# Attention loop: value products and their evacuation regrouped in pairs of query blocks, with the two halves of PSUM bank 7 used in turn

A Trainium2 kernel in raw Bass, reviewed for correctness before it was run.

## The reference

~~~python
import math
import jax, jax.numpy as jnp
from jax import lax
import numpy as np
D_MODEL = 1024
BATCH = 1
SEQ = 512
DEPTH = 1
HEAD_DIM = 64
HEADS_PER_GROUP = D_MODEL // 2 // HEAD_DIM
ATTN_PATTERN = ((128, 1), (512, 4), (2048, 16))
N_ATTN_GROUPS = len(ATTN_PATTERN)
ATTN_WIDTH = HEADS_PER_GROUP * HEAD_DIM
QKV_GROUP_WIDTH = N_ATTN_GROUPS * ATTN_WIDTH
BLK = 128
SSM_WIDTH = D_MODEL // 2
SSM_GROUP = 16
SSM_GROUPS = SSM_WIDTH // SSM_GROUP
SSM_STATE = 64
DT_MIN = 1e-3
DT_MAX = 1e-1
D_FF = ((8 * D_MODEL + 3 * 256 - 1) // (3 * 256)) * 256
EPS = 1e-6
IN_COLS = 3 * QKV_GROUP_WIDTH + SSM_WIDTH + 2 * D_MODEL
SPLIT_POINTS = (QKV_GROUP_WIDTH, 2 * QKV_GROUP_WIDTH, 3 * QKV_GROUP_WIDTH,
                3 * QKV_GROUP_WIDTH + SSM_WIDTH, 3 * QKV_GROUP_WIDTH + SSM_WIDTH + D_MODEL)
kernel_name = "hybrid_gated_dilated_attn_s5_swiglu"
def rms_norm(t, gain):
    t32 = t.astype(jnp.float32)
    y = t32 * lax.rsqrt(jnp.mean(t32 * t32, axis=-1, keepdims=True) + EPS) * gain.astype(jnp.float32)
    return y.astype(t.dtype)
def head_rms_norm(t, gain):
    t32 = t.astype(jnp.float32)
    return t32 * lax.rsqrt(jnp.mean(t32 * t32, axis=-1, keepdims=True) + EPS) * gain.astype(jnp.float32)
def dilated_window_attention(q, k, v, window, dilation):
    b_, L, H, E = q.shape
    span = window // dilation
    unit = dilation * BLK
    Lp = -(-L // unit) * unit
    M = Lp // dilation
    nb = M // BLK
    def to_blocks(t):
        t = jnp.pad(t, ((0, 0), (0, Lp - L), (0, 0), (0, 0)))
        t = t.reshape(b_, M, dilation, H, E).transpose(0, 2, 3, 1, 4)
        return t.reshape(b_, dilation, H, nb, BLK, E)
    def with_prev(t):
        prev = jnp.pad(t[:, :, :, :-1], ((0, 0), (0, 0), (0, 0), (1, 0), (0, 0), (0, 0)))
        return jnp.concatenate([prev, t], axis=4)
    qb = to_blocks(q)
    kw = with_prev(to_blocks(k))
    vw = with_prev(to_blocks(v))
    s = jnp.einsum('brhnqe,brhnke->brhnqk', qb, kw) * (HEAD_DIM ** -0.5)
    qi = jnp.arange(BLK)[:, None]
    ki = jnp.arange(2 * BLK)[None, :]
    dist = BLK + qi - ki
    blk = jnp.arange(nb)[:, None, None]
    mask = (dist >= 0) & (dist <= span) & (blk * BLK + ki - BLK >= 0)
    s = jnp.where(mask, s, -jnp.inf)
    m = jnp.max(s, axis=-1, keepdims=True)
    p = jnp.exp(s - m)
    denom = jnp.sum(p, axis=-1, keepdims=True)
    o = jnp.einsum('brhnqk,brhnke->brhnqe', p, vw) / denom
    lse = (m + jnp.log(denom))[..., 0]
    o = o.reshape(b_, dilation, H, M, E).transpose(0, 3, 1, 2, 4).reshape(b_, Lp, H, E)[:, :L]
    lse = lse.reshape(b_, dilation, H, M).transpose(0, 3, 1, 2).reshape(b_, Lp, H)[:, :L]
    return o, lse
def dilated_attention(q, k, v, g_q, g_k):
    b_, L, _ = q.shape
    shape = (b_, L, N_ATTN_GROUPS, HEADS_PER_GROUP, HEAD_DIM)
    q = head_rms_norm(q.reshape(shape), g_q)
    k = head_rms_norm(k.reshape(shape), g_k)
    v = v.reshape(shape).astype(jnp.float32)
    outs, lses = [], []
    for gi, (window, dilation) in enumerate(ATTN_PATTERN):
        o, lse = dilated_window_attention(q[:, :, gi], k[:, :, gi], v[:, :, gi], window, dilation)
        outs.append(o)
        lses.append(lse)
    w = jax.nn.softmax(jnp.stack(lses, axis=0), axis=0)
    out = jnp.sum(w[..., None] * jnp.stack(outs, axis=0), axis=0)
    return out.reshape(b_, L, ATTN_WIDTH)
def _complex_linear_combine(e1, e2):
    a1r, a1i, b1r, b1i = e1
    a2r, a2i, b2r, b2i = e2
    ar = a2r * a1r - a2i * a1i
    ai = a2r * a1i + a2i * a1r
    br = a2r * b1r - a2i * b1i + b2r
    bi = a2r * b1i + a2i * b1r + b2i
    return (ar, ai, br, bi)
def s5_ssm(u, lam_re, lam_im, log_dt, b_re, b_im, c_re, c_im, d_skip):
    b_, L, _ = u.shape
    u = u.astype(jnp.float32)
    lr = lam_re.astype(jnp.float32)
    li = lam_im.astype(jnp.float32)
    dt = jnp.exp(log_dt.astype(jnp.float32))[:, None]
    mag = jnp.exp(lr * dt)
    ang = li * dt
    abar_re = mag * jnp.cos(ang)
    abar_im = mag * jnp.sin(ang)
    nr = abar_re - 1.0
    ni = abar_im
    den = lr * lr + li * li
    cr = ((nr * lr + ni * li) / den)[..., None]
    ci = ((ni * lr - nr * li) / den)[..., None]
    br = b_re.astype(jnp.float32)
    bi = b_im.astype(jnp.float32)
    bbar_re = cr * br - ci * bi
    bbar_im = cr * bi + ci * br
    ug = u.reshape(b_, L, SSM_GROUPS, SSM_GROUP)
    bu_re = jnp.einsum('blgc,gpc->lbgp', ug, bbar_re)
    bu_im = jnp.einsum('blgc,gpc->lbgp', ug, bbar_im)
    a_re = jnp.broadcast_to(abar_re[None, None], (L, 1, SSM_GROUPS, SSM_STATE))
    a_im = jnp.broadcast_to(abar_im[None, None], (L, 1, SSM_GROUPS, SSM_STATE))
    _, _, xr, xi = lax.associative_scan(_complex_linear_combine, (a_re, a_im, bu_re, bu_im), axis=0)
    y = (jnp.einsum('lbgp,gcp->blgc', xr, c_re.astype(jnp.float32))
         - jnp.einsum('lbgp,gcp->blgc', xi, c_im.astype(jnp.float32)))
    return y.reshape(b_, L, SSM_WIDTH) + d_skip.astype(jnp.float32) * u
def setup_inputs(seed: int = 0) -> dict:
    key = jax.random.key(seed)
    ks = jax.random.split(key, 24)
    f32 = jnp.float32
    def normal(k, shape, scale):
        return jax.random.normal(k, shape, f32) * scale
    n_idx = jnp.arange(SSM_STATE, dtype=f32)
    return {
        "x": normal(ks[0], (BATCH, SEQ, D_MODEL), 1.0),
        "g_mix": 1.0 + normal(ks[1], (DEPTH, D_MODEL), 0.02),
        "w_in": normal(ks[2], (DEPTH, D_MODEL, IN_COLS), D_MODEL ** -0.5),
        "g_q": 1.0 + normal(ks[3], (DEPTH, HEAD_DIM), 0.02),
        "g_k": 1.0 + normal(ks[4], (DEPTH, HEAD_DIM), 0.02),
        "w_attn_proj": normal(ks[5], (DEPTH, ATTN_WIDTH, D_MODEL), ATTN_WIDTH ** -0.5),
        "lambda_re": -0.5 + normal(ks[6], (DEPTH, SSM_GROUPS, SSM_STATE), 0.01),
        "lambda_im": math.pi * n_idx + normal(ks[7], (DEPTH, SSM_GROUPS, SSM_STATE), 0.01),
        "log_dt": jax.random.uniform(ks[8], (DEPTH, SSM_GROUPS), f32, math.log(DT_MIN), math.log(DT_MAX)),
        "b_re": normal(ks[9], (DEPTH, SSM_GROUPS, SSM_STATE, SSM_GROUP), (2 * SSM_GROUP) ** -0.5),
        "b_im": normal(ks[10], (DEPTH, SSM_GROUPS, SSM_STATE, SSM_GROUP), (2 * SSM_GROUP) ** -0.5),
        "c_re": normal(ks[11], (DEPTH, SSM_GROUPS, SSM_GROUP, SSM_STATE), (2 * SSM_STATE) ** -0.5),
        "c_im": normal(ks[12], (DEPTH, SSM_GROUPS, SSM_GROUP, SSM_STATE), (2 * SSM_STATE) ** -0.5),
        "d_skip": normal(ks[13], (DEPTH, SSM_WIDTH), 1.0),
        "w_glu_a": normal(ks[14], (DEPTH, SSM_WIDTH, D_MODEL), SSM_WIDTH ** -0.5),
        "w_glu_b": normal(ks[15], (DEPTH, SSM_WIDTH, D_MODEL), SSM_WIDTH ** -0.5),
        "w_out": normal(ks[16], (DEPTH, D_MODEL, D_MODEL), D_MODEL ** -0.5),
        "g_ffn": 1.0 + normal(ks[17], (DEPTH, D_MODEL), 0.02),
        "w_ffn_gate": normal(ks[18], (DEPTH, D_MODEL, D_FF), D_MODEL ** -0.5),
        "w_ffn_up": normal(ks[19], (DEPTH, D_MODEL, D_FF), D_MODEL ** -0.5),
        "w_ffn_down": normal(ks[20], (DEPTH, D_FF, D_MODEL), D_FF ** -0.5),
    }
def reference(x, g_mix, w_in, g_q, g_k, w_attn_proj, lambda_re, lambda_im, log_dt,
              b_re, b_im, c_re, c_im, d_skip, w_glu_a, w_glu_b, w_out,
              g_ffn, w_ffn_gate, w_ffn_up, w_ffn_down):
    for l in range(DEPTH):
        h = rms_norm(x, g_mix[l])
        z = h @ w_in[l]
        q, k, v, u, gate_a, gate_s = jnp.split(z, SPLIT_POINTS, axis=-1)
        a = dilated_attention(q, k, v, g_q[l], g_k[l]).astype(x.dtype)
        a_out = a @ w_attn_proj[l]
        y = s5_ssm(u, lambda_re[l], lambda_im[l], log_dt[l], b_re[l], b_im[l],
                   c_re[l], c_im[l], d_skip[l])
        y = jax.nn.gelu(y).astype(x.dtype)
        s_out = (y @ w_glu_a[l]) * jax.nn.sigmoid(y @ w_glu_b[l])
        mix = jax.nn.sigmoid(gate_a) * a_out + jax.nn.sigmoid(gate_s) * s_out
        x = x + mix @ w_out[l]
        h2 = rms_norm(x, g_ffn[l])
        x = x + (jax.nn.silu(h2 @ w_ffn_gate[l]) * (h2 @ w_ffn_up[l])) @ w_ffn_down[l]
    return x
_drawn_inputs = setup_inputs
def setup_inputs(seed=0):
    import zlib
    import numpy as np
    out = dict(_drawn_inputs(seed))
    spreads = {}
    factors = {'g_mix': 8.0,
     'g_q': 8.0,
     'g_k': 8.0,
     'lambda_re': 64.0,
     'lambda_im': 39.088,
     'log_dt': 39.408,
     'b_re': 55.128,
     'b_im': 56.256,
     'c_re': 55.448,
     'c_im': 55.392,
     'g_ffn': 3.942}
    for name, (base, spread) in spreads.items():
        noise = np.random.default_rng([zlib.crc32(name.encode()), seed]).standard_normal(out[name].shape)
        drawn = base * np.exp(spread * noise) if base else spread * noise
        out[name] = __import__('jax').numpy.asarray(drawn.astype(out[name].dtype))
    for name, factor in factors.items():
        out[name] = (out[name] * factor).astype(out[name].dtype)
    return out
~~~

## The kernel before

This version passed the check below.

Parts that the change does not touch are left out, as marked.

~~~python
from contextlib import ExitStack
import numpy as np
import concourse.bass as bass
from concourse import mybir
F32 = mybir.dt.float32
F32R = mybir.dt.float32r
ALU = mybir.AluOpType
ACT = mybir.ActivationFunctionType
AX_X = mybir.AxisListType.X
P = 128
SEQ = 512
DM = 1024
TB = SEQ // P
KT = DM // P
HD = 64
NPAIR = 4
AW = 512
FF = 2816
FT = FF // P
FB = FF // 256
EPS = 1e-6
NG = 32
NPR = NG // 2
CH = 16
CL = 8
NC = SEQ // CL
WRAW = 4
WSPL = 2
WARM = 13
X_PIECES = ((0, 1), (1, 2), (2, 4), (4, 6), (6, 8))
W_V0 = 0
W_U = W_V0 + 4
W_V1 = W_U + 4
W_QK = W_V1 + 4
W_V2 = W_QK + 24
W_GATE = W_V2 + 4
W_MIX = W_GATE + 16
W_OUT = W_MIX + 12
W_FFN = W_OUT + 8
FP = 3
W_DOWN = W_FFN + 4 * FP
W_END = W_DOWN + FT
TWO_PI = 6.283185307179586
# ... lines 44 to 46 left out
ROUND = 12582912.0
PI_BELOW = 3.1415925
NEG = -1.0e30
N_PARAMS = 3
PARAMS = 16 * N_PARAMS
SMALL = 3 + 2 * KT + CH + 4
def build(nc, t):
    with ExitStack() as ctx:
        sems = {}
        def sem(name):
            if name not in sems:
                sems[name] = ctx.enter_context(nc.semaphore(name))
            return sems[name]
        def sb(stack, name, shape, dt=F32):
            return stack.enter_context(nc.sbuf_tensor(name, shape, dt))
# ... lines 62 to 78 left out
        with nc.sbuf_tensor("early", [P, 34816], F32) as early:
# ... lines 80 to 131 left out
        attn_stack = ExitStack()
        o_sum = sb(attn_stack, "o_sum", [P, NPAIR * 2, SEQ])
        attn_stack.close()
        aT_hi = sb(late_stack, "aT_hi", [P, 4, SEQ], F32R)
# ... lines 136 to 144 left out
        V_AT, V_STEP = 3072, 12544
        vt = [off(V_AT + b * V_STEP, 1536).rearrange("p (g n c) -> p g n c", g=3, n=TB) for b in range(2)]
        qT = off(4608, 1536).rearrange("p (g t) -> p g t", g=3)
        kT = off(6144, 1536).rearrange("p (g t) -> p g t", g=3)
# ... lines 149 to 176 left out
        ps = ctx.enter_context(nc.psum_tensor("ps", [P, 8, 512], F32))
        z_d = nc.dram_tensor("z_d", (9, SEQ, AW), F32, kind="Internal").ap()
        u_d = nc.dram_tensor("u_d", (NG * CH, CL, NC), F32, kind="Internal").ap()
        k_d = nc.dram_tensor("k_d", (NG, CH, CL * CH), F32, kind="Internal").ap()
        y_d = nc.dram_tensor("y_d", (NG * CH, CL, NC), F32, kind="Internal").ap()
        o_d = nc.dram_tensor("o_d", (SEQ, 4 * NPAIR), F32, kind="Internal").ap()
        w_d = nc.dram_tensor("w_d", (2, 2 * NPAIR, SEQ), F32, kind="Internal").ap()
# ... lines 184 to 186 left out
        act_evac, dve_evac = sem("act_evac"), sem("dve_evac")
        misc_act, misc_dve = sem("misc_act"), sem("misc_dve")
        params_in = sem("params_in")
        xt_loaded = [sem(f"xt_loaded{n}") for n in range(TB + 1)]
# ... lines 191 to 208 left out
        k_stored, toep_in, xst_zeroed = sem("k_stored"), sem("toep_in"), sem("xst_zeroed")
        s_done, scan_step, xst_done, y_done = sem("s_done"), sem("scan_step"), sem("xst_done"), sem("y_done")
        y_stored, yT_hi_done, yT_lo_done = sem("y_stored"), sem("yT_hi_done"), sem("yT_lo_done")
        zt_qk_in, zt_v_in = sem("zt_qk_in"), sem("zt_v_in")
        qk_turned, scores_done, prob_done, prob_turned, o_done = (
            sem("qk_turned"), sem("scores_done"), sem("prob_done"), sem("prob_turned"), sem("o_done"))
        stats_done, stats_out, stats_in = sem("stats_done"), sem("stats_out"), sem("stats_in")
        cmb_dve, cmb_act, shares_done, shares_turned, shares_flat_done, shares_stored, spread_used, a_done, aT_hi_done, aT_lo_done = (
            sem("cmb_dve"), sem("cmb_act"), sem("shares_done"), sem("shares_turned"), sem("shares_flat_done"), sem("shares_stored"),
            sem("spread_used"), sem("a_done"),
            sem("aT_hi_done"), sem("aT_lo_done"))
        shares_spread = [sem(f"shares_spread{i}") for i in range(NPAIR)]
        glu_done, mix_mul, mix_done, mix_hi_done, mix_lo_done = (
            sem("glu_done"), sem("mix_mul"), sem("mix_done"), sem("mix_hi_done"), sem("mix_lo_done"))
        x1_in = sem("x1_in")
        hn_done, t_done, b_hi_done, b_lo_done = sem("hn_done"), sem("t_done"), sem("b_hi_done"), sem("b_lo_done")
        sum_done, op_hi_done, op_lo_done, op_used = sem("sum_done"), sem("op_hi_done"), sem("op_lo_done"), sem("op_used")
        p1_copied, c_steps, c_silu = sem("p1_copied"), sem("c_steps"), sem("c_silu")
        s_raw_done, s_hi_done, s_lo_done = sem("mid_done"), sem("mid_hi_done"), sem("mid_lo_done")
        down_done, out_done, out_stored = sem("down_done"), sem("out_done"), sem("out_stored")
        MA_C, MA_W1, MA_K, MA_Y = 1, 5, 6, 10
        MD_W1, MD_S = 4, 5
        MA_PAIR, MD_PAIR = 11, 15
        MA_ATT, MD_ATT = MA_Y + NPAIR * MA_PAIR, MD_S + NPAIR * MD_PAIR
        def ma_probT(u):
            return 3 + u + 1
        def md_scores(u):
            return 3 + u + 1 + max(0, (u - 2) // 2)
        def md_out(n):
            return 3 + min(8, 2 * n + 4) + n + 1
        AE_U, DE_U = 0, 4
        AE_Z, DE_Z = AE_U + 18, DE_U + 18
        AE_G, DE_G = AE_Z + 16, DE_Z + 16
        AE_GLU, DE_GLU = AE_G + 8, DE_G + 8
        DE_MIX = DE_GLU + 8
        DE_OUT = DE_MIX + 8
        BANK = (4, 5, 6, 0, 1, 2, 3)
        C_U2, C_U3, C_21, C_U4, C_22, C_11, C_12 = range(1, 8)
        BANK_READ = (0, C_U2, C_U3, C_21, C_22, C_11, C_12)
        TILE_OF = {0: 0, 3: 2, 5: 2}
        SUM_OF = {4: 1, 1: 2, 2: 3, 6: 4}
        def unit(f, p):
            return 2 * (f - FP) + p
        def op_at(i, r):
            if i >= 3:
                return (w_hi, w_lo)[r][:, (i - 3) // 2, (i - 3) % 2 * 512:(i - 3) % 2 * 512 + 512]
            return wx[r][:, i * 512:(i + 1) * 512]
        def partner(i, r):
            if i < 3:
                at = (hT_hi, hT_lo)[r][:, 2 + 2 * i:4 + 2 * i]
            else:
                at = (h2_hi, h2_lo)[r][:, 2 * (i - 3):2 * (i - 3) + 2]
            return at.rearrange("p m t -> p (m t)").rearrange("p (k t) -> p k t", k=4)
        def partner_raw(i):
            if i in (0, 5, 6):
                k, t0 = {0: (0, 0), 5: (4, 0), 6: (4, 256)}[i]
                return hn[:, k:k + 4, t0:t0 + 256]
# ... lines 266 to 273 left out
        def wait_apart(eng, *waits):
            values = [eng.to_reg(value) for _, value in waits]
            eng.wait_ge(params_in, PARAMS)
            for (s, _), value in zip(waits, values):
                eng.wait_ge(s, value)
        def store_z(eng, sec, par):
            eng.dma_start(z_d[bass.ds(sec, 1)].rearrange("s (m p) c -> p (s m) c", p=P),
                          zs[:, bass.ds(par, 1)].rearrange("p b m c -> p (b m) c")).then_inc(z_stored, 16)
        TAB = {}
        ctx.enter_context(nc.allow_non_contiguous_dma(reason="small parameters"))
        block = ctx.enter_context(nc.Block())
        def in_cols(cc):
            return lambda j, h: t["w_in"][bass.ds((2 * j + h) * P, P), bass.ds(cc * 512, 512)]
        def cols(w, c):
            return lambda j, h: w[(2 * j + h) * P:(2 * j + h + 1) * P, c * 512:(c + 1) * 512]
        @block.sync
        def _(sp):
            def load(w, j, src, slot=None):
                if not (isinstance(w, int) and w < WRAW):
                    sp.wait_ge(w_lo_done, w - WRAW + 1)
                for h in range(2):
# ... lines 295 to 335 left out
            def load_rows(sec, dst, i, done):
                src = z_d[sec][:, bass.ds(i * P, P)]
                if sec % 3 == 0:
                    sp.dma_start(dst.rearrange("p (n c) -> p n c", n=TB), src.rearrange("(n p) c -> p n c", p=P)
# ... lines 340 to 347 left out
            def load_values(i):
                for g in range(3):
                    load_rows(6 + g, late[:, bass.ds((i % 2) * V_STEP + (V_AT + g * 512), 512)], i, zt_v_in)
            sp.wait_ge(z_stored, 16 * 7)
            load_pair(0, range(4))
# ... lines 353 to 357 left out
            with sp.Fori(1, NPAIR) as i:
# ... lines 359 to 361 left out
                load(W_GATE + 4 * i + 1, 1, in_cols(i + 10))
                sp.wait_ge(o_done, 4 * i - 3)
                load_values(i)
                for j in range(2, 4):
# ... lines 366 to 381 left out
            with sp.Fori(0, FP) as f:
                for j in range(4):
                    sp.wait_ge(w_lo_done, W_FFN - WRAW + 1 + j + 4 * f)
                    for h, name in enumerate(("w_ffn_gate", "w_ffn_up")):
                        sp.dma_start(w_raw[:, j, h * 512:(h + 1) * 512].rearrange("p (k c) -> p k c", k=2),
                                     t[name][2 * j * P:(2 * j + 2) * P, bass.ds(f * 256, 256)]
                                     .rearrange("(k p) c -> p k c", p=P)).then_inc(raw_landed[j], 16)
            def blocks(f, j):
# ... lines 390 to 404 left out
            def down(j, row):
                for h in range(2):
                    sp.dma_start(w_raw[:, j, h * 512:(h + 1) * 512],
                                 t["w_ffn_down"][bass.ds(row * P, P), h * 512:(h + 1) * 512]).then_inc(raw_landed[j], 16)
            for j in (0, 2, 1, 3):
                tile_used(FB - 1, j)
# ... lines 411 to 580 left out
        def _(act):
# ... lines 582 to 677 left out
            for b in range(4):
                act.wait_ge(y_done, 1 + max(0, b - 1))
                if b < 2:
                    nc.scalar.activation(by_group[:, 0:8, b], ps[:, 4 + b].rearrange("p (q c) -> p q c", q=8),
# ... lines 682 to 685 left out
            with act.Fori(0, NPAIR // 2) as i2:
                for b in range(2):
# ... lines 688 to 692 left out
                    for u in range(9):
                        if u < 8:
                            act.wait_ge(misc_dve, MD_S + md_scores(u) + MD_PAIR * i)
                            n, h = u // 2, u % 2
                            if u >= 2:
# ... lines 698 to 710 left out
                        if u >= 1:
# ... lines 712 to 714 left out
                            if v >= 4:
                                act.wait_ge(o_done, 4 * i + v // 2 - 1)
                            nc.scalar.activation(probT[:, v % 4, k0:512], ps[:, 6, k0:512], ACT.Copy).then_inc(misc_act, 1)
                        if u in (1, 4, 7):
# ... lines 719 to 739 left out
            for i in range(NPAIR):
                for h in range(2):
                    act.dma_start(shares[h * HD:(h + 1) * HD, i],
                                  w_d[:, 2 * i + h].unsqueeze(0).to_broadcast([HD, 2, SEQ])).then_inc(shares_spread[i], 16)
            hi(w + 2, w + 2)
            act.wait_ge(glu_done, 4)
# ... lines 746 to 821 left out
            MORE = 64 * (FB - FP)
# ... lines 823 to 867 left out
        def _(dve):
            lo = subtracter(dve)
            V = nc.vector
# ... lines 871 to 962 left out
            def z_sums(c):
                dve.wait_ge(z_sq, c + 1)
                V.tensor_reduce(z_ss, zsq[:, 0:2048].rearrange("p (g e) -> p g e", e=HD), AX_X, ALU.add).then_inc(z_step, 1)
                dve.wait_ge(z_step, 2 * c + 1)
                V.tensor_scalar(z_ss, z_ss, 1.0 / HD, EPS, ALU.mult, ALU.add).then_inc(z_step, 1)
                dve.wait_ge(z_step, 2 * c + 2)
                V.reciprocal(z_r, z_ss).then_inc(z_sum, 1)
            def z_scale(c):
                zh = zs[:, bass.ds(c % 2, 1)].rearrange("p b m (g e) -> p (b m g) e", e=HD)
                wait_apart(dve, (z_root, c + 1))
                V.tensor_tensor(z_t, z_r, z_r, ALU.mult).then_inc(z_newton, 1)
# ... lines 974 to 979 left out
                dve.wait_ge(z_newton, 4 * c + 4)
                V.tensor_tensor(zh, zh, z_r.unsqueeze(2).to_broadcast([P, 32, HD]), ALU.mult).then_inc(z_scaled, 1)
            def z_chunk(c, first=False, also=(), tables=(0, 0, 0, 0)):
                lo(W_QK + 4 * c + 1, 1)
# ... lines 984 to 1001 left out
                for m in (1, 3):
                    evac_rows(zs[:, bass.ds(c % 2, 1), m].rearrange("p b c -> p (b c)"), m, W_QK + 4 * c + 3)
            z_chunk(0, True, tables=(2, 1, 2, 1))
            z_chunk(1, tables=(2, 0, 0, 1))
            dve.wait_ge(uc_loaded, 16 * CL)
            for f in (1, 3, 5, 7):
                dve.wait_ge(w1_filled, f + 1)
                V.tensor_copy(w1T[:, f // 4, f % 4 * 4:f % 4 * 4 + 4].rearrange("p q x -> p (q x)"),
                              ps[:, 4 + f % 4]).then_inc(misc_dve, 1)
            dve.wait_ge(dve_tab, n_tab[0] + 1)
            dve.wait_ge(misc_act, MA_K)
# ... lines 1013 to 1040 left out
                dve.wait_ge(k_stored, 64)
                scan(V.tensor_tensor(zr, s_re, r_re, ALU.mult), False)
                scan(V.tensor_tensor(tmp, s_im, r_im, ALU.mult))
                scan(V.tensor_tensor(zr, zr, tmp, ALU.add))
            def turn_im():
                scan(V.tensor_tensor(zi, s_im, r_re, ALU.mult), False)
                V.tensor_tensor(tmp, s_re, r_im, ALU.mult).then_inc(misc_dve, 1)
                dve.wait_ge(misc_dve, MD_S)
                dve.wait_ge(scan_step, n_scan[0])
                scan(V.tensor_tensor(zi, zi, tmp, ALU.subtract))
            def scan_re():
                scan(V.tensor_tensor_scan(yr, m8row_f, zr, 0.0, ALU.mult, ALU.add))
            def scan_im():
                scan(V.tensor_tensor_scan(yi, m8row_f, zi, 0.0, ALU.mult, ALU.add))
            def back_re():
                dve.wait_ge(xst_zeroed, 1)
                scan(V.tensor_tensor(cut_c(zr), cut_c(yr), cut_c(r_re), ALU.mult), False)
                scan(V.tensor_tensor(cut_c(tmp), cut_c(yi), cut_c(r_im), ALU.mult))
                to_states(0, scan, ALU.subtract)
            def back_im():
                scan(V.tensor_tensor(cut_c(zi), cut_c(yi), cut_c(r_re), ALU.mult), False)
                scan(V.tensor_tensor(cut_c(tmp), cut_c(yr), cut_c(r_im), ALU.mult))
                to_states(1, scan, ALU.add)
            z_chunk(4, also=(turn_re, turn_im))
            z_chunk(5, also=(scan_re, scan_im))
            z_chunk(6, also=(back_re, lambda: None, back_im))
            def add_o(i, n):
                V.tensor_copy(o_sum[:, bass.ds(2 * i, 1), n * P:(n + 1) * P].rearrange("p b t -> p (b t)"), ps[:, 7, 0:P])
                V.tensor_copy(o_sum[:, bass.ds(2 * i + 1, 1)].rearrange("p o (x y b) -> p (o b) y x", y=4, b=4)[:, n],
                              ps[:, 7, P:2 * P].rearrange("p (y x) -> p y x", y=4)).then_inc(misc_dve, 1)
            def gate_out(i, m):
                dve.wait_ge(gemm_steps, 4 * (W_GATE + 3) + m + 1 + 16 * i)
                V.tensor_tensor(gate[:, bass.ds(i * 4 + m, 1)].rearrange("p b c -> p (b c)"), ps[:, m],
                                norm_all[:, :], ALU.mult).then_inc(dve_evac, 1)
            with dve.Fori(0, NPAIR // 2) as i2:
                for b in range(2):
                    i = i2 * 2 + b
                    lo(W_GATE + 1 + 4 * i, 1)
                    for g in range(3):
                        dve.wait_ge(qk_turned, 6 * i + g + 4)
                        V.tensor_copy(kT[:, g], ps[:, 4 + (3 + g) % 4]).then_inc(misc_dve, 1)
                    for u in range(10):
                        if u < 8:
                            n, h = u // 2, u % 2
                            wait_apart(dve, (scores_done, 8 * i + u + 1),
                                       *([(prob_done, 8 * i + u - 1)] if u >= 2 else []))
                            k0 = 0 if n else P
                            V.tensor_tensor_reduce(negs[:, u % 2, k0:256], ps[:, 4 + u % 2, k0:256], masks[:, k0:256],
                                                   -1.0, 3.0e38, ALU.add, ALU.min, ost[b][:, 0, n, h, 0:1])
                            V.tensor_tensor_reduce(negs[:, u % 2, 256:512], ps[:, 4 + u % 2, 256:512], masks[:, 256:512],
                                                   -1.0, 3.0e38, ALU.add, ALU.min, ost[b][:, 1, n, h, 0:1]
                                                   ).then_inc(misc_dve, 1)
                        if u == 6:
                            wait_apart(dve, (yT_hi_done, i + 1))
                            V.tensor_tensor(yT_lo[:, bass.ds(i, 1)].rearrange("p m (c i) -> p (m c) i", i=CL),
                                            yT_raw[:, bass.ds(i, 1)].rearrange("p m (i c) -> p (m c) i", i=CL),
                                            yT_hi[:, bass.ds(i, 1)].bitcast(F32).rearrange("p m (c i) -> p (m c) i", i=CL),
                                            ALU.subtract).then_inc(yT_lo_done, 1)
                        if u >= 3 and u % 2:
                            n = (u - 3) // 2
                            dve.wait_ge(o_done, 4 * i + n + 1)
                            add_o(i, n)
                        if u == 9:
                            V.tensor_copy(stats.rearrange("p s n c -> p (s n) c")[:, :, bass.ds(4 * i, 4)],
                                          ost[b].rearrange("p s n h e -> p (s n) (h e)")).then_inc(stats_done, 1)
                        if u in (1, 4, 7):
                            lo(W_GATE + u // 3 + 2 + 4 * i, u // 3 + 2)
                        if u == 8:
                            for m in range(3):
                                gate_out(i, m)
                    gate_out(i, 3)
            n_cmb = [0]
            def step(ins, sync=True):
                n_cmb[0] += 1
                ins.then_inc(cmb_dve, 1)
                if sync:
                    dve.wait_ge(cmb_dve, n_cmb[0])
            stat = lambda s, e: (stats_nat, stats[:, 0])[1 - s].rearrange("p n (g e) -> p n g e", e=2)[:, :, :, e]
            def combine():
                dve.wait_ge(stats_in, 16)
                step(V.tensor_tensor(cmb[:, 2, 0], stat(0, 0), stat(1, 0), ALU.min))
                for s in range(2):
                    step(V.tensor_tensor(cmb[:, 0, s], cmb[:, 2, 0], stat(s, 0), ALU.subtract), s == 1)
                dve.wait_ge(cmb_act, 1)
                for s in range(2):
                    step(V.tensor_tensor(cmb[:, 3, s], cmb[:, 1, s], stat(s, 1), ALU.mult), s == 1)
                step(V.tensor_tensor(cmb[:, 2, 0], cmb[:, 3, 0], cmb[:, 3, 1], ALU.add))
                step(V.reciprocal(cmb[:, 2, 1], cmb[:, 2, 0]))
                for s in range(2):
                    ins = V.tensor_tensor(shares_nat.rearrange("p (s g n) -> p s n g", s=2, n=TB)[:, s], cmb[:, 1, s], cmb[:, 2, 1], ALU.mult)
                ins.then_inc(shares_done, 1)
            def combined(i):
                dve.wait_ge(shares_spread[i], 32)
                V.tensor_tensor(a_raw[:, i], o_sum[:, 2 * i], shares[:, i, 0], ALU.mult)
                V.tensor_tensor(a_tmp[:, i], o_sum[:, 2 * i + 1], shares[:, i, 1], ALU.mult).then_inc(spread_used, 1)
                dve.wait_ge(spread_used, i + 1)
                V.tensor_tensor(a_raw[:, i], a_raw[:, i], a_tmp[:, i], ALU.add).then_inc(a_done, 1)
# ... lines 1138 to 1201 left out
            def columns_out(f):
                for m in range(4):
                    dve.wait_ge(gemm_steps, 4 * (W_FFN + 3) + m + 1 + 16 * f)
                    out = sg[:, m] if m < 2 else s_raw[:, bass.ds(f * 2 + m - 2, 1)].rearrange("p b c -> p (b c)")
                    V.tensor_tensor(out, ps[:, m], norm_all[:, :], ALU.mult).then_inc(ffn_evac, 1)
            def gated(f):
                for m in range(2):
                    dve.wait_ge(silu_done, 2 * f + m + 1)
                    dve.wait_ge(ffn_evac, 4 * f + m + 3)
                    s_at = s_raw[:, bass.ds(f * 2 + m, 1)].rearrange("p b c -> p (b c)")
                    V.tensor_tensor(s_at, s_at, sg[:, m], ALU.mult).then_inc(s_raw_done, 1)
            def swiglu(f):
# ... lines 1214 to 1243 left out
            def merge_of(f, i):
                if i == 1:
                    dve.wait_ge(p1_copied, f - (FP - 1))
                    merged(f, C_U2, u2_f, 1, p1_f)
                elif i == 2:
                    merged(f, C_U3, u3_f, 2, u2_f, needs=C_U2)
                elif i == 3:
                    dve.wait_ge(s_raw_done, 2 * f)
                    merged(f, C_21, blk(2), 3, u3_f, ALU.subtract, needs=C_U3)
# ... lines 1253 to 1335 left out
        def _(pe):
            T = nc.tensor
# ... lines 1338 to 1376 left out
            for h in range(2):
                for k, (a, b) in enumerate(((0, 0), (1, 0), (0, 1))):
                    if k == 0:
                        pe.wait_ge(hT_hi_done, h + 1)
                        pe.wait_ge(w_hi_done if h else w_hi_first, 1)
                    elif k == 1:
                        pe.wait_ge(hT_lo_done, h + 1)
                    else:
                        pe.wait_ge(w_lo_done if h else w_lo_first, 1)
                    for m in range(4):
                        ins = T.matmul(ps[:, m], h_acts[a][:, h, m * P:(m + 1) * P], (w_hi, w_lo)[b][:, 0, h * 512:(h + 1) * 512],
                                       start=h == 0 and k == 0, stop=False)
                        if h and k == 2:
                            ins.then_inc(gemm_steps, 1)
            def rest_of_first():
# ... lines 1392 to 1425 left out
            for f in range(8):
                if f >= 4:
                    pe.wait_ge(misc_act if f % 2 == 0 else misc_dve, (MA_C if f % 2 == 0 else 0) + (f - 4) // 2 + 1)
                for x in range(4):
                    ins = T.transpose(ps[:, 4 + f % 4, x * P:(x + 1) * P],
# ... lines 1431 to 1442 left out
            pe.wait_ge(misc_act, MA_K)
            pe.wait_ge(misc_dve, MD_W1)
            for r in range(2):
                for q in range(NPR):
# ... lines 1447 to 1465 left out
            for b in (2, 3):
                for q in range(4 * b - 8, 4 * b - 4):
                    for r in range(2):
                        for c in range(2):
                            for h in range(2):
                                T.matmul(ps[64 * c:64 * c + 64, 4 + h, q * NC:(q + 1) * NC],
                                         out_rows(r, q)[64 * h:64 * h + 64, 64 * c:64 * c + 64],
                                         xst[64 * h:64 * h + 64, r, q, h], start=r == 0 and q == 0,
                                         stop=r == 1, skip_group_check=True)
                for q in range(4 * b, 4 * b + 4):
                    at = q % 4 * 2 * NC
                    for r in range(2):
                        T.matmul(ps[:, 4 + b, at:at + 2 * NC], out_rows(r, q), xst[:, r, q].rearrange("p h c -> p (h c)"),
                                 start=r == 0 and q % 4 == 0, stop=r == 1, skip_group_check=True)
            for q in range(NPR):
                ins = from_kernel(q)
                if q in (7, 11, 15):
                    ins.then_inc(y_done, 1)
            def scores(i, n):
                heads = (slice(0, 64), slice(64, 128))
                k0 = 0 if n else P
                q = slice(n * P, (n + 1) * P)
                for h in range(2):
                    if n:
                        pe.wait_ge(misc_dve, MD_S + md_scores(2 * n - 2 + h) + MD_PAIR * i)
                    T.matmul(ps[:, 4 + h, k0:256], qT[heads[h], 0, q], kT[heads[h], 0, n * P - P + k0:n * P + P],
                             start=True, stop=True)
                for g in (1, 2):
                    for h in range(2):
                        ins = T.matmul(ps[:, 4 + h, (g + 1) * P:(g + 2) * P], qT[heads[h], g, q], kT[heads[h], g, q],
                                       start=True, stop=True)
                        if g == 2:
                            ins.then_inc(scores_done, 1)
            def turn_prob(i, u):
                pe.wait_ge(prob_done, 8 * i + u + 1)
                if u:
                    pe.wait_ge(misc_act, MA_Y + ma_probT(u - 1) + MA_PAIR * i)
                for x in range(0 if u // 2 else 1, 4):
                    ins = T.transpose(ps[:, 6, x * P:(x + 1) * P], prob[:, u % 2, x * P:(x + 1) * P], ident[:, :])
                ins.then_inc(prob_turned, 1)
            def values(i, n, b):
                pe.wait_ge(misc_act, MA_Y + ma_probT(2 * n + 1) + MA_PAIR * i)
                if n == 0:
                    pe.wait_ge(zt_v_in, 16 * 9 * i + 16 * 9)
                else:
                    pe.wait_ge(misc_dve, MD_S + md_out(n - 1) + MD_PAIR * i)
                terms = ([(0, 0, n - 1)] if n else []) + [(0, 1, n), (1, 2, n), (1, 3, n)]
                for s, blk, key in terms:
                    g = (0, 0, 1, 2)[blk]
                    for h in range(2):
                        ins = T.matmul(ps[h * HD:(h + 1) * HD, 7, s * P:(s + 1) * P], vt[b][:, g, key, h * HD:(h + 1) * HD],
                                       probT[:, (2 * n + h) % 4, blk * P:(blk + 1) * P],
                                       start=blk in ((0 if n else 1), 2), stop=blk in (1, 3))
                ins.then_inc(o_done, 1)
            pe.wait_ge(act_evac, AE_Z)
            pe.wait_ge(dve_evac, DE_Z)
            with pe.Fori(0, NPAIR // 2) as i2:
                for b in range(2):
                    i = i2 * 2 + b
                    pe.wait_ge(zt_qk_in, 16 * 10 * i + 16 * 10)
                    pe.wait_ge(misc_dve, MD_S + md_scores(7) - MD_PAIR + MD_PAIR * i)
                    def gate_bank_free(m):
                        pe.wait_ge(dve_evac, DE_Z - 3 + m + 4 * i)
                    gates = columns(W_GATE + 4 * i, 4, by_feature, h_acts, gate_bank_free)
                    for s in range(6):
                        if s < 3:
                            pe.wait_ge(misc_act, MA_Y + (-3, -2, 0)[s] + MA_PAIR * i)
                        if s == 3:
                            pe.wait_ge(misc_dve, MD_S + MD_PAIR * i)
                        if s == 4:
                            for _ in range(4):
                                next(gates)
                            pe.wait_ge(zt_k_in, 16 * 8 * i + 16 * 8)
                        if s >= 4:
                            pe.wait_ge(misc_act, MA_Y + s - 3 + MA_PAIR * i)
                        for n in range(TB):
                            ins = T.transpose(ps[:, 4 + s % 4, n * P:(n + 1) * P], zt[:, s, n], ident[:, :])
                        ins.then_inc(qk_turned, 1)
                    next(gates)
                    pe.wait_ge(misc_act, MA_Y + 3 + MA_PAIR * i)
                    pe.wait_ge(misc_dve, MD_S + 3 + MD_PAIR * i)
                    for u in range(10):
                        if u < 8 and u % 2 == 0:
                            scores(i, u // 2)
                        for _ in range((1, 1, 1, 2, 1, 1, 2, 1, 0, 1)[u]):
                            next(gates)
                        if 1 <= u < 9:
                            turn_prob(i, u - 1)
                        if u >= 3 and u % 2:
                            values(i, (u - 3) // 2, b)
            def by_act(a0):
                return lambda m: pe.wait_ge(act_evac, a0 + m + 1)
            def by_dve(d0):
                return lambda m: pe.wait_ge(dve_evac, d0 + m + 1)
            pe.wait_ge(yT_lo_done, 4)
            w = W_MIX
            run(columns(w, 2, by_feature, y_acts, by_dve(DE_G - 4)))
            products_b = columns(w + 2, 2, by_feature, y_acts, by_act(AE_G))
            for _ in range(5):
                next(products_b)
            pe.wait_ge(shares_done, 1)
            pe.wait_ge(misc_act, MA_ATT)
            pe.wait_ge(misc_dve, MD_ATT)
            T.transpose(ps[0:64, 4, 0:P], shares_nat, ident[:, :]).then_inc(shares_turned, 1)
            run(products_b)
            run(columns(w + 4, 2, by_feature, y_acts, by_dve(DE_G)))
            run(columns(w + 6, 2, by_feature, y_acts, by_act(AE_G + 4)))
            for c in range(2):
                run(columns(w + 8 + 2 * c, 2, by_feature, a_acts, by_dve(DE_G + 4 + 4 * c), split_rows(aT_lo_done, 0)))
            for c in range(2):
                run(columns(W_OUT + 4 * c, 4, by_feature, h_acts, by_dve(DE_GLU + 4) if c == 0 else lambda m: None,
                            split_rows(mix_lo_done, 0), 4 * c))
            def ffn(f, j):
                w = W_FFN + j + 4 * f
                pe.wait_ge(w_lo_done, w + 1)
                for m in range(4):
                    if j == 0:
                        if isinstance(f, int):
                            pe.wait_ge(dve_evac, DE_MIX + m + 1)
                        else:
                            pe.wait_ge(ffn_evac, 4 * f - 3 + m)
                    if isinstance(f, int) and m == 0:
                        pe.wait_ge(h2_lo_done, 2 * j + 2)
                    for h in range(2):
                        for k, (a, b) in enumerate(((0, 0), (1, 0), (0, 1))):
                            at_w = m // 2 * 512 + h * 256 + m % 2 * P
                            ins = T.matmul(ps[:, m], (w_hi, w_lo)[b][:, j % WSPL, at_w:at_w + P],
                                           (h2_hi, h2_lo)[a][:, 2 * j + h, :], start=j == 0 and h == 0 and k == 0,
                                           stop=j == 3 and h == 1 and k == 2)
                    ins.then_inc(gemm_steps, 1)
            ffn(0, 0)
# ... lines 1597 to 1612 left out
            def seven(f, first=False):
                for p in range(2):
                    for i in range(7):
                        pe.wait_ge(op_lo_done, 7 * unit(f, p) + i + 1)
                        if first and p == 0:
                            pe.wait_ge(b_lo_done, i + 1)
                            if i == 3:
                                pe.wait_ge(ffn_evac, 4 * FP)
                        elif p == 0 and i == 0:
                            pe.wait_ge(p1_copied, f - FP)
                        elif p == 0:
                            pe.wait_ge(c_steps, 7 * (f - FP) - 7 + BANK_READ[i])
                        for g in range(2):
                            for h in range(2):
                                for k, (a, b) in enumerate(((0, 0), (1, 0), (0, 1))):
                                    ins = T.matmul(ps[:, BANK[i], g * 256:g * 256 + 256],
                                                   op_at(i, b)[:, h * 256 + g * P:h * 256 + g * P + P], partner(i, a)[:, 2 * p + h],
                                                   start=p == 0 and g == 0 and h == 0 and k == 0,
                                                   stop=p == 1 and h == 1 and k == 2,
                                                   skip_group_check=True)
                        ins.then_inc(op_used, 1)
# ... lines 1634 to 1636 left out
            def down(w, j, row, first, last):
                pe.wait_ge(w_lo_done, w + 1)
                pe.wait_ge(s_lo_done, row + 1)
                for x, m in enumerate((7, 4, 5, 6, 0, 1, 2, 3) if first else range(KT)):
                    if first and m == BANK[0]:
                        pe.wait_ge(p1_copied, FB - FP)
                    elif first and m != 7:
                        pe.wait_ge(c_steps, 7 * (FB - 1 - FP) + BANK_READ[BANK.index(m)])
                    for k, (a, b) in enumerate(((0, 0), (1, 0), (0, 1))):
                        ins = T.matmul(ps[:, m], (w_hi, w_lo)[b][:, j % WSPL, m * P:(m + 1) * P], h_acts[a][:, j % 2, :],
                                       start=first and k == 0, stop=last and k == 2, skip_group_check=not (first or last))
                    if last:
                        ins.then_inc(down_done, 1)
                    elif x % 2:
                        ins.then_inc(gemm_steps, 1)
            down(W_DOWN, 0, 0, True, False)
# ... lines 1653 to 1663 left out
def parameters(p):
# ... lines 1665 to 1669 left out
    eye16 = np.tile(np.eye(CH, dtype=np.float32), (P // CH, 1))
    gains = [np.tile(p[name].reshape(HD, 1), (2, 1)) for name in ("g_q", "g_k")]
# ... lines 1672 to 1676 left out
def kernel(**inputs):
# ... lines 1678 to 1683 left out
    for name, a in {**large, **parameters(inputs), **constants()}.items():
# ... lines 1685 to 1688 left out
        dram[name] = nc.dram_tensor("in_" + name, a.shape, mybir.dt.from_np(a.dtype), kind="ExternalInput").ap()
    dram["out"] = nc.dram_tensor("out_0", (DM, SEQ), F32, kind="ExternalOutput").ap()
# ... lines 1691 to 1694 left out
~~~

## The change

The change handles attention outputs two query blocks at a time. PE issues `values` for blocks 0 and 1 at step 5 and for blocks 2 and 3 at step 9. The results alternate between columns 0–255 and 256–511 of bank 7, so a product no longer waits for the block just before it to be copied out. DVE does all eight score reductions before any `add_o`, which takes copies out of the score path, and the `misc_dve` formulas are renumbered to match.

~~~diff
--- before.py
+++ after.py
@@ -232,11 +232,11 @@
         MA_ATT, MD_ATT = MA_Y + NPAIR * MA_PAIR, MD_S + NPAIR * MD_PAIR
         def ma_probT(u):
             return 3 + u + 1
         def md_scores(u):
-            return 3 + u + 1 + max(0, (u - 2) // 2)
+            return 3 + u + 1
         def md_out(n):
-            return 3 + min(8, 2 * n + 4) + n + 1
+            return 3 + 8 + n + 1
         AE_U, DE_U = 0, 4
         AE_Z, DE_Z = AE_U + 18, DE_U + 18
         AE_G, DE_G = AE_Z + 16, DE_Z + 16
         AE_GLU, DE_GLU = AE_G + 8, DE_G + 8
@@ -1064,11 +1064,11 @@
             z_chunk(4, also=(turn_re, turn_im))
             z_chunk(5, also=(scan_re, scan_im))
             z_chunk(6, also=(back_re, lambda: None, back_im))
             def add_o(i, n):
-                V.tensor_copy(o_sum[:, bass.ds(2 * i, 1), n * P:(n + 1) * P].rearrange("p b t -> p (b t)"), ps[:, 7, 0:P])
+                V.tensor_copy(o_sum[:, bass.ds(2 * i, 1), n * P:(n + 1) * P].rearrange("p b t -> p (b t)"), ps[:, 7, n % 2 * 256:n % 2 * 256 + P])
                 V.tensor_copy(o_sum[:, bass.ds(2 * i + 1, 1)].rearrange("p o (x y b) -> p (o b) y x", y=4, b=4)[:, n],
-                              ps[:, 7, P:2 * P].rearrange("p (y x) -> p y x", y=4)).then_inc(misc_dve, 1)
+                              ps[:, 7, n % 2 * 256 + P:n % 2 * 256 + 2 * P].rearrange("p (y x) -> p y x", y=4)).then_inc(misc_dve, 1)
             def gate_out(i, m):
                 dve.wait_ge(gemm_steps, 4 * (W_GATE + 3) + m + 1 + 16 * i)
                 V.tensor_tensor(gate[:, bass.ds(i * 4 + m, 1)].rearrange("p b c -> p (b c)"), ps[:, m],
                                 norm_all[:, :], ALU.mult).then_inc(dve_evac, 1)
@@ -1095,12 +1095,12 @@
                             V.tensor_tensor(yT_lo[:, bass.ds(i, 1)].rearrange("p m (c i) -> p (m c) i", i=CL),
                                             yT_raw[:, bass.ds(i, 1)].rearrange("p m (i c) -> p (m c) i", i=CL),
                                             yT_hi[:, bass.ds(i, 1)].bitcast(F32).rearrange("p m (c i) -> p (m c) i", i=CL),
                                             ALU.subtract).then_inc(yT_lo_done, 1)
-                        if u >= 3 and u % 2:
-                            n = (u - 3) // 2
-                            dve.wait_ge(o_done, 4 * i + n + 1)
-                            add_o(i, n)
+                        if u in (7, 9):
+                            for n in (u - 7, u - 6):
+                                dve.wait_ge(o_done, 4 * i + n + 1)
+                                add_o(i, n)
                         if u == 9:
                             V.tensor_copy(stats.rearrange("p s n c -> p (s n) c")[:, :, bass.ds(4 * i, 4)],
                                           ost[b].rearrange("p s n h e -> p (s n) (h e)")).then_inc(stats_done, 1)
                         if u in (1, 4, 7):
@@ -1506,15 +1506,15 @@
             def values(i, n, b):
                 pe.wait_ge(misc_act, MA_Y + ma_probT(2 * n + 1) + MA_PAIR * i)
                 if n == 0:
                     pe.wait_ge(zt_v_in, 16 * 9 * i + 16 * 9)
-                else:
-                    pe.wait_ge(misc_dve, MD_S + md_out(n - 1) + MD_PAIR * i)
+                elif n >= 2:
+                    pe.wait_ge(misc_dve, MD_S + md_out(n - 2) + MD_PAIR * i)
                 terms = ([(0, 0, n - 1)] if n else []) + [(0, 1, n), (1, 2, n), (1, 3, n)]
                 for s, blk, key in terms:
                     g = (0, 0, 1, 2)[blk]
                     for h in range(2):
-                        ins = T.matmul(ps[h * HD:(h + 1) * HD, 7, s * P:(s + 1) * P], vt[b][:, g, key, h * HD:(h + 1) * HD],
+                        ins = T.matmul(ps[h * HD:(h + 1) * HD, 7, n % 2 * 256 + s * P:n % 2 * 256 + (s + 1) * P], vt[b][:, g, key, h * HD:(h + 1) * HD],
                                        probT[:, (2 * n + h) % 4, blk * P:(blk + 1) * P],
                                        start=blk in ((0 if n else 1), 2), stop=blk in (1, 3))
                 ins.then_inc(o_done, 1)
             pe.wait_ge(act_evac, AE_Z)
@@ -1550,10 +1550,11 @@
                         for _ in range((1, 1, 1, 2, 1, 1, 2, 1, 0, 1)[u]):
                             next(gates)
                         if 1 <= u < 9:
                             turn_prob(i, u - 1)
-                        if u >= 3 and u % 2:
-                            values(i, (u - 3) // 2, b)
+                        if u in (5, 9):
+                            for n in (u // 2 - 2, u // 2 - 1):
+                                values(i, n, b)
             def by_act(a0):
                 return lambda m: pe.wait_ge(act_evac, a0 + m + 1)
             def by_dve(d0):
                 return lambda m: pe.wait_ge(dve_evac, d0 + m + 1)
~~~

## The check

The check is the build for the chip, then a run in the instruction-level simulator with its race detector on. The run must end, and the outputs must be finite and agree with the reference within bounds. The ways it can end:

A. it passes
B. a data race: two accesses to the same memory (SBUF, PSUM or DRAM) that nothing orders, a PSUM bank conflict among them
C. a semaphore race: a wait that different increments can meet, or an increment or clear that is not ordered with a wait and can change what the wait sees
D. deadlock or hang: instructions wait on each other for ever, whether the build finds the cycle, the simulator stops, or the run times out
E. NaN or inf turns up in an output or on the way
F. wrong values: finite, but they differ from the reference by more than the check allows
G. a read of memory that was never written or still holds another tile's data, or an access out of bounds
H. the build refuses the kernel: no space, an operand or instruction that the hardware rules do not allow, or a check of the builder such as low-precision accumulation
I. the chip stops the program with an error

## The review, before the run

**Counts on `misc_dve`.** Per pair, DVE gives 3 (kT) + 8 (scores) + 4 (`add_o`) = 15 = `MD_PAIR`. `add_o(0)` now follows score 7 in step 7, so `md_scores(u) = 3+u+1` gives 4..11 and `md_out(n) = 3+8+n+1` gives 12..15. Both match program order. The pair-start wait `md_scores(7) - MD_PAIR` still means the last score of the previous pair. Only DVE increments this semaphore here, in order.

**Indices.** `u//2-2, u//2-1` gives 0,1 at u=5 and 2,3 at u=9. DVE's `(u-7, u-6)` gives 0,1 and 2,3. The bank 7 slices stay within 512 columns and agree on both engines.

**probT, four slots.** ACT's copies v=4,5 wait for `o_done` 4i+1, and v=6,7 wait for 4i+2. PE issues both products at u=5 after `turn_prob(4)`, which needs only copy 3, and copy 3 has no `o_done` wait. There is no cycle and no early overwrite. In the next pair, copy 0 follows `turn_prob(0)`, which PE issues after `values(3)`.

**Deadlock.** DVE at u=7 needs `o_done` 4i+2, produced at PE u=5. That step needs score 4 and gate step 12, both available. SP's `o_done` wait of `4 * i - 3` is met later than before but still met. The vt buffer being refilled was last used two pairs back, so it is free.

**Bank 7 at pair start.** Transpose s=3 waits `MD_S + MD_PAIR * i`, so all four `add_o` of the previous pair are done. The kT copy out of bank 7 is covered by `MD_S + 3 + MD_PAIR * i` before the u loop.

**Written bits.** A `start` in one half clears the bits of the whole bank, but the other half's groups are already closed and their data stays. The h halves lie in different quadrants. Values are safe.

**Bank 7 between PE and DVE.** The halves are disjoint bytes but belong to one 2 KiB bank, and both engines touch all 128 partitions. The Trainium skill's PSUM page says that a TensorE write and a VectorE read of one bank and quadrant at once collide even on disjoint columns, so the order must hold for the bank.

- `values(1)` against `add_o(0)`: safe. DVE has waited for `scores_done` 8i+8, from `scores(3)` at PE u=6, issued after both products.
- `values(2)` against `add_o(1)`: not ordered. For i=0, PE waits for `MD_S + md_out(0)` = 5+12 = 17. `add_o(1)` is what raises the count to 18, and it reads columns 256–511 while PE may write 0–255. The other PE waits before this point (`prob_done`, `ma_probT(5)`, gate weights) do not depend on `add_o(1)`. Timing probably keeps the two apart, but no semaphore does.
- `values(3)` against `add_o(2)`: not ordered, and likely to overlap in time. `values(2)` raises `o_done` to 4i+3, which releases `add_o(2)` to read columns 0–255. PE goes straight on to `values(3)`, which writes 256–511 after waiting only for `ma_probT(7)` and `md_out(1)` = 18. That count was reached back at DVE step 7. ACT's copy 7 can run during the last gate product and `values(2)`, so PE has little reason to stall. DVE's `gate_out` 0–2 need gate steps 13–15, issued by PE u=7, so DVE is probably already waiting.

The previous `md_out(n - 1)` wait emptied the bank before each new product. `elif n >= 2` with `md_out(n - 2)` protects only the half. The other visible PSUM hand-offs are by whole bank.

**Least trusted place:** the wait in `values` for n = 2 and 3 together with the `add_o` waits. If the detector compared PSUM by bytes only, the change would pass, since the numerics are unchanged.

A 0.13, B 0.80, C 0.01, D 0.02, E 0.005, F 0.015, G 0.005, H 0.01, I 0.005

Forecast: B

## The result

The version failed with a data race.

~~~text
PsumBankConflict: PSUM bank conflict (core 0): PE WRITE(ps) and the earlier DVE READ(ps) both use PSUM bank 7, partitions 0-31, and nothing orders them: the earlier instruction is DVE instruction #213 and engine PE is only synchronized with DVE instructions through #211. Two engines may not access one 2048-byte PSUM bank within the same 32-partition quadrant at the same time, reads included and whether or not their bytes overlap (here partitions 0-127 on DVE and 0-63 on PE): the bank is one single-ported RAM per partition and the hardware does not arbitrate. On trn2 the NEFF runs to completion and NRT reports TRAINIUM_NC_ERROR_TYPE_PSUM_COLLISION (NRT_EXEC_COMPLETED_WITH_ERR, code 1004), a colliding read can return corrupted data and a colliding Activation or DVE write is mostly dropped; measured for every pairing of a PE write, an Activation read or write and a DVE read or write in one block, clean across quadrants and across banks. Order the two with a semaphore wait, or put them on different banks. (neuron-cc's scheduler fences such pairs, in a pass concourse does not run; Tile serializes the accesses to each PSUM bank.)
Prior Instruction I-3153 : DVE TensorCopy out=[dt.float32@o_sum_set:R[DVE_tmp_3158][[4096, 128], [4, 4], [16, 32]]] in=[dt.float32@ps_set+3968:[[4096, 128], [1, 128]]]  update:S[misc_dve]++1
Current Instruction I-5472 :  PE Matmult wait:S[misc_dve]>=R[PE_tmp_5469] out=[dt.float32@ps_set+3584:[[4096, 64], [1, 128]]] in=[dt.float32@late_set+9728:[[26624, 128], [1, 128]], dt.float32@late_set+3200:[[26624, 128], [1, 64]]] start_tensor_calc=True stop_tensor_calc=False tile_size=(128, 64) tile_position=(0, 0) 
Prior Instruction Traceback:
  File
~~~

## The repair

A later version passed the same check. Against the failing version:

~~~diff
--- before.py
+++ after.py
@@ -1091,20 +1091,20 @@
                                                    -1.0, 3.0e38, ALU.add, ALU.min, ost[b][:, 1, n, h, 0:1]
                                                    ).then_inc(misc_dve, 1)
                         if u == 6:
                             wait_apart(dve, (yT_hi_done, i + 1))
                             V.tensor_tensor(yT_lo[:, bass.ds(i, 1)].rearrange("p m (c i) -> p (m c) i", i=CL),
                                             yT_raw[:, bass.ds(i, 1)].rearrange("p m (i c) -> p (m c) i", i=CL),
                                             yT_hi[:, bass.ds(i, 1)].bitcast(F32).rearrange("p m (c i) -> p (m c) i", i=CL),
                                             ALU.subtract).then_inc(yT_lo_done, 1)
                         if u in (7, 9):
+                            dve.wait_ge(o_done, 4 * i + u - 5)
                             for n in (u - 7, u - 6):
-                                dve.wait_ge(o_done, 4 * i + n + 1)
                                 add_o(i, n)
                         if u == 9:
                             V.tensor_copy(stats.rearrange("p s n c -> p (s n) c")[:, :, bass.ds(4 * i, 4)],
                                           ost[b].rearrange("p s n h e -> p (s n) (h e)")).then_inc(stats_done, 1)
                         if u in (1, 4, 7):
                             lo(W_GATE + u // 3 + 2 + 4 * i, u // 3 + 2)
                         if u == 8:
                             for m in range(3):
                                 gate_out(i, m)
@@ -1502,19 +1502,19 @@
                     pe.wait_ge(misc_act, MA_Y + ma_probT(u - 1) + MA_PAIR * i)
                 for x in range(0 if u // 2 else 1, 4):
                     ins = T.transpose(ps[:, 6, x * P:(x + 1) * P], prob[:, u % 2, x * P:(x + 1) * P], ident[:, :])
                 ins.then_inc(prob_turned, 1)
             def values(i, n, b):
                 pe.wait_ge(misc_act, MA_Y + ma_probT(2 * n + 1) + MA_PAIR * i)
                 if n == 0:
                     pe.wait_ge(zt_v_in, 16 * 9 * i + 16 * 9)
                 elif n >= 2:
-                    pe.wait_ge(misc_dve, MD_S + md_out(n - 2) + MD_PAIR * i)
+                    pe.wait_ge(misc_dve, MD_S + md_out(1) + MD_PAIR * i)
                 terms = ([(0, 0, n - 1)] if n else []) + [(0, 1, n), (1, 2, n), (1, 3, n)]
                 for s, blk, key in terms:
                     g = (0, 0, 1, 2)[blk]
                     for h in range(2):
                         ins = T.matmul(ps[h * HD:(h + 1) * HD, 7, n % 2 * 256 + s * P:n % 2 * 256 + (s + 1) * P], vt[b][:, g, key, h * HD:(h + 1) * HD],
                                        probT[:, (2 * n + h) % 4, blk * P:(blk + 1) * P],
                                        start=blk in ((0 if n else 1), 2), stop=blk in (1, 3))
                 ins.then_inc(o_done, 1)
             pe.wait_ge(act_evac, AE_Z)
~~~

## Which parts matter

Each of these was run through the same check:

- only the part of the repair at lines 1100 to 1101 (from `for n in (u - 7, u - 6):`) of the failing version: failed with a data race, as before
- only the part of the repair at lines 1511 to 1511 (from `pe.wait_ge(misc_dve, MD_S + md_out(n - 2) + MD_PAIR * i)`) of the failing version: failed with a data race ("PsumBankConflict: PSUM bank conflict (core 0): DVE READ(ps) and the earlier PE WRITE(ps) both use PSUM bank 7, partitions 0-31, and nothing orders them: the earlier instruction is PE instruction #1456 and engine DVE is only synchronized with PE instructions through #1449. Two engines may not access one 2048-byte PSUM bank within the same 32-partition quadrant at the same time, reads included and whether or not their bytes overlap (here partitions 0-63 on PE and 0-127 on DVE): the bank is one single-ported RAM per partition and the hardware does not arbit")

## Why

**The cause.** The change puts `values` for even blocks in columns 0–255 of bank 7 and for odd blocks in columns 256–511. It then orders PE and DVE by column half. In `values`, `elif n >= 2` waits for `md_out(n - 2)`, the copy of the same half two blocks earlier. In the DVE loop, `dve.wait_ge(o_done, 4 * i + n + 1)` releases each `add_o` as soon as its own half is written. The Trainium skill's PSUM page gives the rule by bank and 32-partition quadrant, with disjoint columns included, so both waits are too weak. The version before used `md_out(n - 1)`, which emptied the bank before each new product.

**The reported conflict.** `ps` has 512 columns per bank, so bank 7 starts at 3584. The PE write at `ps_set+3584` is column 0, 64 partitions, hence `s=0`, `h=0`. It has `stop_tensor_calc=False` and waits on `misc_dve`, so its first term is block 0 and n is 2 or 3. Column 0 makes n even, so this is `values(2)`. The stationary operand agrees: `late_set+3200` is `V_AT` 3072 plus 128, which is key 1.

The DVE read at `ps_set+3968` is column 384, the second copy of `add_o` for an odd n. The wait before transpose s=3 already covers the previous pair's `add_o(3)`, so this is `add_o(1)`.

With i=0, `values(2)` waits for `MD_S + md_out(0)` = 5 + 12 = 17, and the second copy of `add_o(0)` meets it. `add_o(1)` raises the count to 18, and nothing on PE waits for that before `values(2)`; the first PE wait for it is the one in `values(3)`. The message fits: PE is synchronised through #211, and the two copies of `add_o(1)` follow as #212 and #213.

**The second conflict.** With only the PE line repaired, the run fails the other way: a DVE read against a PE write at #1456, with DVE synchronised only through #1449. `values(2)` ends by raising `o_done` to 4i+3, which releases `add_o(2)`, while PE goes on to the eight matmuls of `values(3)`. If #1449 is the last matmul of `values(2)`, #1456 is the seventh of `values(3)`. That is the last term with `h=0`, which agrees with "partitions 0-63 on PE". The same distance would arise for `add_o(0)` against `values(1)`. That pair is ordered, because DVE at u=7 has already waited for `scores_done` 8i+8, raised by matmuls issued after `values(1)`.

**The repair.** Both parts are needed, and the runs of each alone decide this.

- `md_out(1)` makes `values(2)` wait until `add_o(0)` and `add_o(1)` have both finished. For n=3 it is the same value as before, so only n=2 changes. Without this part the original race returns.
- `dve.wait_ge(o_done, 4 * i + u - 5)` asks for 4i+4 at u=9, so both products are finished before either is copied. Without this part the second race appears. At u=7 it asks for 4i+2, which the `scores_done` wait already implies.

PE and DVE now own the whole bank in turn, so this is a cure and not a silencing of the check. The column halves, the regrouped steps and the new `md_scores` and `md_out` formulas stay unchanged in the passing version and are not at fault.

**Not settled.** The messages do not say which value of i was running. Keeping the finer waits and placing the odd blocks in another bank is the other way the message offers; it was not run, and no free bank is shown.

## On a chip

Yes, where the accesses overlap in time: the Trainium skill's PSUM page reports, as measured on trn2, that such a pair raises `PSUM_COLLISION` (status 1004) and that colliding reads mostly return wrong data, which here would go into `o_sum`. Whether these instructions would overlap on a chip is not shown; the code only shows that no semaphore keeps them apart.

## The review in hindsight

The review was right and found both conflicts, each of which a run above confirms. The deciding step was to treat the bank as the unit of order: "The halves are disjoint bytes but belong to one 2 KiB bank, and both engines touch all 128 partitions." It then asked, for each product, which earlier `add_o` the wait really covers. The numbers 17 and 18 for `values(2)` against `add_o(1)` are the first failure reported.

It also closed `values(1)` against `add_o(0)` through the `scores_done` wait, which the code bears out. The repair's wait at u=7 would order that pair too, so its pass does not test the point. It expected the second conflict to be the one likely to overlap in time and said of the first "Timing probably keeps the two apart, but no semaphore does." The check named the first, because a missing order is enough. That is no error in the forecast.

## What to carry to other kernels

When two engines are to work on different halves of one PSUM tile, check whether the halves share a 2 KiB bank and a 32-partition quadrant; if they do, semaphores must order the accesses as if they touched the same bytes, and two reads by different engines must be ordered as well. When a wait moves from "the previous block" to "the block two back", list every access that the old wait also covered and find what orders it now. Check both directions, the writer against the earlier read and the reader against the next write, because here each needed its own wait.
